# A change to a kernel

A Trainium2 kernel in Tile for eight cores. Each change is traced through the code before it is run; then its result is given, and at the end why.

## The inputs

From the reference program:

~~~python
D_MODEL = 1024
BATCH = 1
SEQ = 2048
DEPTH = 2
CTX_LEN = 256
GRID_W = 64
Q_BLOCK = 128
ROPE_THETA = 10000.0
EPS = 1e-6
MLA_HEADS = 6
MLA_Q_RANK = 256
MLA_KV_RANK = 128
MLA_NOPE = 64
MLA_ROPE = 32
MLA_V = 64
MLA_WIDTH = MLA_HEADS * MLA_V
GQA_HEADS = 6
GQA_KV_HEADS = 2
GQA_HEAD_DIM = 64
GQA_WIDTH = GQA_HEADS * GQA_HEAD_DIM
CONV_CH = 256
CONV_K = 31
MIX_WIDTH = MLA_WIDTH + GQA_WIDTH + CONV_CH
L_MLA_KV = 0
L_MLA_KR = L_MLA_KV + MLA_KV_RANK
L_GQA_K = L_MLA_KR + MLA_ROPE
L_GQA_V = L_GQA_K + GQA_KV_HEADS * GQA_HEAD_DIM
KV_COLS = L_GQA_V + GQA_KV_HEADS * GQA_HEAD_DIM
OFF_MLA_Q = 0
OFF_KV = OFF_MLA_Q + MLA_Q_RANK
OFF_GQA_Q = OFF_KV + KV_COLS
OFF_CONV = OFF_GQA_Q + GQA_WIDTH
OFF_GATE = OFF_CONV + 2 * CONV_CH
IN_COLS = OFF_GATE + MIX_WIDTH
kernel_name = "hybrid_mla_gqa_conformer_dit"
_drawn_inputs = setup_float32
def setup_float32(seed: int = 0) -> dict:
    key = jax.random.key(0)
    ks = jax.random.split(key, 24)
    f32 = jnp.float32
    nrm = lambda k, shape, s: jax.random.normal(k, shape, f32) * s
    L, D = DEPTH, D_MODEL
    return {
        'x': nrm(ks[0], (BATCH, SEQ, D), 1.0),
        'c': nrm(ks[1], (BATCH, D), 1.0),
        'ctx': nrm(ks[2], (BATCH, CTX_LEN, D), 1.0),
        'c_ctx': nrm(ks[3], (D,), 1.0),
        'norm_w': 1.0 + nrm(ks[4], (L, D), 0.05),
        'w_mod': nrm(ks[5], (L, D, 3 * D), 0.5 * D ** -0.5),
        'b_mod': nrm(ks[6], (L, 3 * D), 0.02),
        'w_in': nrm(ks[7], (L, D, IN_COLS), D ** -0.5),
        'mla_q_norm': 1.0 + nrm(ks[8], (L, MLA_Q_RANK), 0.05),
        'mla_w_uq': nrm(ks[9], (L, MLA_Q_RANK, MLA_HEADS * (MLA_NOPE + MLA_ROPE)), MLA_Q_RANK ** -0.5),
        'mla_kv_norm': 1.0 + nrm(ks[10], (L, MLA_KV_RANK), 0.05),
        'mla_w_ukv': nrm(ks[11], (L, MLA_KV_RANK, MLA_HEADS * (MLA_NOPE + MLA_V)), MLA_KV_RANK ** -0.5),
        'gqa_q_norm': 1.0 + nrm(ks[12], (L, GQA_HEAD_DIM), 0.05),
        'gqa_k_norm': 1.0 + nrm(ks[13], (L, GQA_HEAD_DIM), 0.05),
        'conv_dw_w': nrm(ks[14], (L, CONV_K, CONV_CH), CONV_K ** -0.5),
        'conv_dw_b': nrm(ks[15], (L, CONV_CH), 0.02),
        'conv_ln_w': 1.0 + nrm(ks[16], (L, CONV_CH), 0.05),
        'conv_ln_b': nrm(ks[17], (L, CONV_CH), 0.02),
        'conv_pw_w': nrm(ks[18], (L, CONV_CH, CONV_CH), CONV_CH ** -0.5),
        'conv_pw_b': nrm(ks[19], (L, CONV_CH), 0.02),
        'w_out': nrm(ks[20], (L, MIX_WIDTH, D), MIX_WIDTH ** -0.5),
        'final_norm_w': 1.0 + nrm(ks[21], (D,), 0.05),
    }
def setup_float32(seed=0):
    import zlib
    import numpy as np
    out = dict(_drawn_inputs(seed))
    spreads = {}
    factors = {'ctx': 8.0,
     'c_ctx': 7.48,
     'norm_w': 8.0,
     'b_mod': 6.087,
     'mla_q_norm': 8.0,
     'mla_w_uq': 4.122,
     'mla_kv_norm': 8.0,
     'gqa_q_norm': 8.0,
     'gqa_k_norm': 8.0,
     'conv_dw_b': 8.0,
     'conv_ln_w': 8.0,
     'conv_ln_b': 8.0,
     'conv_pw_b': 8.0}
    for name, (base, spread) in spreads.items():
        noise = np.random.default_rng([zlib.crc32(name.encode()), seed]).standard_normal(out[name].shape)
        drawn = base * np.exp(spread * noise) if base else spread * noise
        out[name] = __import__('jax').numpy.asarray(drawn.astype(out[name].dtype))
    for name, factor in factors.items():
        out[name] = (out[name] * factor).astype(out[name].dtype)
    return out
def setup_inputs():
    return {k: jnp.asarray(v).astype(jnp.bfloat16) for k, v in setup_float32(0).items()}
~~~

## The kernel

This version passes the check below. Parts that the changes do not touch are left out, as marked.

~~~python
import numpy as np
import concourse.bass as bass
from concourse import mybir
from concourse.masks import make_identity
F32, F16, BF16 = mybir.dt.float32, mybir.dt.float16, mybir.dt.bfloat16
AF, ALU, AX = mybir.ActivationFunctionType, mybir.AluOpType, mybir.AxisListType
ALL = ("core_a", "core_b", "hbm")
GROUPS = [list(range(8))]
EPS = 1e-6
KONE = 64.0
def input_shard_spec():
    return {
# ... lines 13 to 35 left out
TILES = [(0, 128), (128, 128), (256, 32)]
def kernel(tc, ins, outs):
    nc = tc.nc
    out = outs[0]
    V, S, P, T, SY = nc.vector, nc.scalar, nc.gpsimd, nc.tensor, nc.sync
    pid = nc.partition_id()
    from contextlib import ExitStack
    es = ExitStack()
    with es:
        cst = es.enter_context(tc.sbuf_pool(name="cst", bufs=1))
        wp = es.enter_context(tc.sbuf_pool(name="wp", bufs=1))
        st = es.enter_context(tc.sbuf_pool(name="st", bufs=2))
        kp = es.enter_context(tc.sbuf_pool(name="kp", bufs=2))
        dr = es.enter_context(tc.tile_pool(name="dr", bufs=1, space=bass.MemoryType.DRAM))
        pp = es.enter_context(tc.psum_pool(name="pp", bufs=2))
        cnt = [0]
        def ps_mm(dtype=F32, free=512):
            cnt[0] += 1
            return pp.tile([128, free], dtype, name=f"mm{cnt[0]}", tag="mm", bufs=4)
        def ps_big():
            cnt[0] += 1
            return pp.tile([128, 1024], F32, name=f"big{cnt[0]}", tag="big")
        def ps_o(dtype=F32, free=512):
            cnt[0] += 1
            return pp.tile([128, free], dtype, name=f"po{cnt[0]}", tag="mm", bufs=4)
# ... lines 61 to 73 stand in the diff
                slot, size, bufs = SLOT[tag]
                es_ = mybir.dt.size(dtype)
                free = int(np.prod(shape[1:]))
                t = st.tile([128, size // es_], dtype, name=f"{tag}{cnt[0]}", tag=slot, bufs=bufs)
                v = t[0:shape[0], 0:free]
                if len(shape) == 3:
                    v = v.rearrange("p (a b) -> p a b", b=shape[2])
                return v
            return st.tile(shape, dtype, name=f"{tag}{cnt[0]}", tag=tag, bufs=bufs)
        id32 = cst.tile([128, 128], F32, name="id32")
        id16 = cst.tile([128, 128], F16, name="id16")
        idb = cst.tile([128, 128], BF16, name="idb")
        make_identity(nc, id32[:])
        V.tensor_copy(id16[:], id32[:])
        V.tensor_copy(idb[:], id32[:])
        mhalf = cst.tile([128, 16], F32, name="mhalf")
        V.memset(mhalf[:], -0.5)
        vec = cst.tile([102, 128], BF16, name="vec")
        row = {}
        at = 0
        for nm, n in (("c", 8), ("c_ctx", 8), ("norm_w", 16), ("b_mod", 48), ("mla_q_norm", 4),
                      ("mla_kv_norm", 2), ("conv_dw_b", 4), ("conv_ln_w", 4), ("conv_ln_b", 4), ("conv_pw_b", 4)):
            ap = ins[nm]
            flat = ap[:] if len(ap.shape) == 1 else ap[:, :].flatten()
            S.dma_start(out=vec[at:at + n, :], in_=flat.rearrange("(r p) -> r p", p=128))
            row[nm] = at
            at += n
        dww = cst.tile([124, 128], BF16, name="dww")
        S.dma_start(out=dww[:], in_=ins["conv_dw_w"][:, :, :].flatten().rearrange("(r p) -> r p", p=128))
        wmt = wp.tile([128, 8, 1024], BF16, name="wmt", tag="w_out", bufs=1)
        wm = [wmt[:].rearrange("p a b -> p (a b)")[:, l * 3072:(l + 1) * 3072].rearrange("p (k n) -> p k n", k=8) for l in range(2)]
        for l in range(2):
            SY.dma_start(out=wm[l], in_=ins["w_mod"][l, :, :].rearrange("(k p) n -> p k n", p=128))
        x = [cst.tile([n, 1024], F32, name=f"x{i}") for i, (o, n) in enumerate(TILES)]
        xb = [stile([n, 1024], BF16, f"xb{i}", bufs=1) for i, (o, n) in enumerate(TILES)]
        SY.dma_start(out=xb[0][:], in_=ins["x"][0, 0:128, :])
        SY.dma_start(out=xb[1][:], in_=ins["x"][0, 128:256, :])
        SY.dma_start(out=xb[2][:], in_=ins["ctx"][0, :, :])
        WG = ((256, 672), (1056, 1184, 1312, 1440), (1184, 1312, 1440, 1568), (0, 256), (672, 1056),
              (1568, 1952), (1952, 2336), (2336, 2592))
        def load_weights(l):
            src = ins["w_in"][l, :, :].rearrange("(k p) n -> p k n", p=128)
            wmap = {}
# ... lines 117 to 123 stand in the diff
                        wmap[a, b] = (w, at_ - a)
                        at_ += b - a
            def get(k, a, b):
                for (x0, x1), (w, sh) in wmap.items():
# ... lines 128 to 139 stand in the diff
        def load_wout(l):
            wo = wp.tile([128, 8, 1024], BF16, name=f"wo{l}", tag="w_out", bufs=1)
            SY.dma_start(out=wo[:], in_=ins["w_out"][l, :, :].rearrange("(k p) n -> p k n", p=128))
            return wo
        wts = load_weights(0)
        rope = cst.tile([128, 3, 192], F32, name="rope")
        rtab = nc.inline_tensor(_rope_tables(), name="rope_tab")
        P.dma_start(out=rope[:], in_=rtab[bass.ds(pid * 3, 3), :, :].rearrange("t p f -> p t f"))
# ... lines 148 to 155 stand in the diff
        pv = ps_mm(BF16, 1024)
        T.transpose(pv[:, 0:102], vec[:], idb[0:102, 0:102])
        V.tensor_copy(VT[:], pv[:, 0:102])
        DWT = cst.tile([128, 2, 31, 2], F32, name="DWT")
        pv = ps_mm(BF16, 1024)
        T.transpose(pv[:, 0:124], dww[:], idb[0:124, 0:124])
        V.tensor_scalar(DWT[:].rearrange("p l t c -> p (l t c)"), pv[:, 0:124], 0.5, None, op0=ALU.mult)
        cc = VT[:, 0:16]
        th = cst.tile([128, 16], F32, name="cth")
        S.activation(th[:], cc, AF.Tanh, scale=0.5)
        sc = cst.tile([128, 16], F32, name="csc")
        V.scalar_tensor_tensor(sc[:], th[:], 1.0, cc, op0=ALU.add, op1=ALU.mult)
        V.tensor_scalar(sc[:], sc[:], 0.5, None, op0=ALU.mult)
        s4 = cst.tile([128, 8, 4], F16, name="s4")
        scv = sc[:].rearrange("p (s k) -> p k s", s=2)
        V.tensor_copy(s4[:, :, 0:2], scv)
        V.tensor_tensor(s4[:, :, 2:4], scv, s4[:, :, 0:2], op=ALU.subtract)
        modS = cst.tile([128, 3, 2, 2], F32, name="modS")
        modR = cst.tile([128, 8, 12], F32, name="modR")
        for l in range(2):
            pm = ps_mm()
            for j in range(3):
                for k in range(8):
                    T.matmul(pm[:, j * 4:j * 4 + 4], wm[l][:, k, j * 128:(j + 1) * 128], s4[:, k, :],
# ... lines 180 to 183 left out
            V.tensor_tensor(modS[:, :, l, :], pmv[:, :, 2:4], tmpm[:], op=ALU.add)
        def allgather(dst, src, pattern):
            with tc.collective(replica_groups=GROUPS, shared_outs=[dst], sems=1) as cc_:
                (recv,) = cc_.sems
                inc = cc_.remote_dma_broadcast_einops(dst, src, remote_sem=recv, repeat=pattern)
                cc_.wait_inc(recv, inc, acquire=[dst])
        allgather(modR[:], modS[:].rearrange("p j l s -> p (j l s)"), "R p f -> S p R f")
        MB = cst.tile([128, 24, 2, 2], F32, name="MB")
        modv = modR[:].rearrange("p r (j l s) -> p (r j) l s", j=3, l=2)
        bm = VT[:, row["b_mod"]:row["b_mod"] + 48].rearrange("p (l k) -> p k l", l=2)
        for s in range(2):
            V.tensor_tensor(MB[:, :, :, s], modv[:, :, :, s], bm, op=ALU.add)
        G = cst.tile([128, 2, 2, 8], F32, name="G")
        for l in range(2):
            for s in range(2):
                V.scalar_tensor_tensor(G[:, l, s, :], MB[:, 8:16, l, s], 1.0,
                                       VT[:, row["norm_w"] + 8 * l: row["norm_w"] + 8 * l + 8],
                                       op0=ALU.add, op1=ALU.mult)
        def gate_bcast(l, s):
            gb = stile([128, 1024], F32, f"gb{s}", bufs=1)
            for hh in range(2):
                pg = ps_mm()
                for j in range(4):
                    gc = stile([128, 128], F32, "gcol")
                    V.tensor_copy(gc[:], MB[:, 16 + hh * 4 + j, l, s:s + 1].broadcast_to([128, 128]))
                    T.matmul(pg[:, j * 128:(j + 1) * 128], gc[:], id32[:], start=True, stop=True)
                S.copy(gb[:, hh * 512:(hh + 1) * 512], pg[:])
            return gb
        def rstd_of(ss, n, w, scale):
            ms = stile([128, 8], F32, "ms")
            rs = stile([128, 8], F32, "rs")
            P.tensor_scalar(ms[0:n, 0:w], ss, scale, EPS, op0=ALU.mult, op1=ALU.add)
            P.tensor_tensor(rs[0:n, 0:w], ms[0:n, 0:w], mhalf[0:n, 0:w], op=ALU.pow)
            return rs[0:n, 0:w]
        negX = [cst.tile([128, 97], F16, name=f"negX{i}") for i in range(4)]
        for z in negX:
            P.memset(z[:], 0.0)
        nx = [0]
        HR = cst.tile([128, 10, 120], F16, name="HR")
        P.memset(HR[:], 0.0)
        def layer(l, wts):
            w, uq, ukv, pw = wts
            last = l == 1
# ... lines 227 to 256 stand in the diff
                gw = gqw[:, j, l, :]
                for i in range(3):
                    V.scalar_tensor_tensor(tab[:, i, 0, :], rope[:, i, 64:128], f, gw, op0=ALU.mult, op1=ALU.mult)
                    sv = rope[:, i, 128:192].rearrange("p (a h f) -> p a h f", a=2, h=2)
                    gv = gw.rearrange("p (a h f) -> p a h f", a=2, h=2)
                    ov = tab[:, i, 1, :].rearrange("p (a h f) -> p a h f", a=2, h=2)
                    for q in range(2):
                        V.scalar_tensor_tensor(ov[:, :, q, :], sv[:, :, q, :], f, gv[:, :, 1 - q, :],
                                               op0=ALU.mult, op1=ALU.mult)
            def do_rope(src, n, nh, d, ct, stb, tag):
                A = stile([128, 6, 64], F32, "ropeA")
                B = stile([128, 6, 64], F32, "ropeB")
# ... lines 269 to 279 stand in the diff
                for k in range(8):
# ... lines 281 to 356 stand in the diff
            VX = cst.tile([128, 8, 1040], F16, name=f"VX{l}", tag="VX")
            VC = cst.tile([128, 1040], F16, name=f"VC{l}", tag="VC")
            for q in range(parts):
                allgather(KD[q][:, :, :], KS[q][:].rearrange("p h t -> p (h t)"), "R p f -> S p R f")
            allgather(VX[:], VS[:].rearrange("p a h d -> p (a h d)"), "R p f -> S p R f")
            allgather(VC[:], VCS[:].rearrange("p a h d -> p (a h d)"), "R p f -> S (R p) f")
            ntok = 256 if last else 288
            YC = stile([128, 2, 348], F16, "YC", bufs=1)
            if not last:
                P.memset(YC[:], 0.0)
            HB = stile([128, 2, 4, 15], F16, "HB", bufs=1)
            if last:
                P.memset(HB[:], 0.0)
            def chmajor(ps, a):
# ... lines 371 to 377 stand in the diff
                S.activation(th[:, 0:ntok], pg[:, 0:ntok], AF.Tanh, scale=0.5)
                V.scalar_tensor_tensor(YC[:, c, 15:271], th[:, 0:256], 1.0, pa[:, 0:256], op0=ALU.add, op1=ALU.mult)
                if not last:
                    V.scalar_tensor_tensor(YC[:, c, 301:333], th[:, 256:288], 1.0, pa[:, 256:288], op0=ALU.add, op1=ALU.mult)
            P.tensor_copy(HB[:, :, 0, :], YC[:, :, 15:30])
            P.tensor_copy(HB[:, :, 1, :], YC[:, :, 256:271])
            if not last:
                P.tensor_copy(HB[:, :, 2, :], YC[:, :, 301:316])
                P.tensor_copy(HB[:, :, 3, :], YC[:, :, 318:333])
# ... lines 387 to 434 stand in the diff
            nwts = None if last else load_weights(1)
            CV = stile([128, 2, 318], F32, "CV", bufs=1)
            for c in range(2):
                V.tensor_copy(YC[:, c, 0:15], HR[:, bass.ds(pid, 1), c * 60 + 15:c * 60 + 30].rearrange("p a t -> p (a t)"))
                V.tensor_copy(YC[:, c, 271:286], HR[:, bass.ds(pid + 2, 1), c * 60:c * 60 + 15].rearrange("p a t -> p (a t)"))
                if not last:
                    V.tensor_copy(YC[:, c, 286:301], HR[:, bass.ds(pid, 1), c * 60 + 45:c * 60 + 60].rearrange("p a t -> p (a t)"))
                    V.tensor_copy(YC[:, c, 333:348], HR[:, bass.ds(pid + 2, 1), c * 60 + 30:c * 60 + 45].rearrange("p a t -> p (a t)"))
            wd = 256 if last else 318
            def conv_tap(c, t):
                dst = CV[:, c, 0:wd]
                src = YC[:, c, t:t + wd]
                wt = DWT[:, l, t, c:c + 1]
                if t == 0:
                    bcol = row["conv_dw_b"] + 2 * l + c
                    V.tensor_scalar(dst, src, wt, VT[:, bcol:bcol + 1], op0=ALU.mult, op1=ALU.add)
                else:
                    V.scalar_tensor_tensor(dst, src, wt, dst, op0=ALU.mult, op1=ALU.add)
            taps = [(c, t) for c in range(2) for t in range(31)]
            yT = gT
            def conv_rest():
                cT = stile([128, 2, 288], F16, "cT", bufs=1)
                for i, (o, n) in enumerate(TILES[0:2] if last else TILES):
                    co = o if i < 2 else 286
                    pt = ps_mm()
                    for c in range(2):
                        T.transpose(pt[0:n, c * 128:(c + 1) * 128], CV[:, c, co:co + n], id32[:])
# ... lines 462 to 465 left out
                    rs = rstd_of(mv[0:n, 1:2], n, 1, 1.0)
                    z = stile([128, 256], F32, "z")
                    V.tensor_scalar(z[0:n], pt[0:n, 0:256], mv[0:n, 0:1], rs, op0=ALU.subtract, op1=ALU.mult)
                    pt2 = ps_mm()
                    for c in range(2):
                        T.transpose(pt2[:, c * 128:c * 128 + n], z[0:n, c * 128:(c + 1) * 128], id32[0:n, 0:n])
                    for c in range(2):
                        zz = stile([128, 128], F32, "zz")
                        lw, lb = row["conv_ln_w"] + 2 * l + c, row["conv_ln_b"] + 2 * l + c
                        V.tensor_scalar(zz[:, 0:n], pt2[:, c * 128:c * 128 + n], VT[:, lw:lw + 1], VT[:, lb:lb + 1],
                                        op0=ALU.mult, op1=ALU.add)
                        th = stile([128, 288], F32, "th")
                        S.activation(th[:, 0:n], zz[:, 0:n], AF.Tanh, scale=0.5)
                        V.scalar_tensor_tensor(cT[:, c, o:o + n], th[:, 0:n], 1.0, zz[:, 0:n], op0=ALU.add, op1=ALU.mult)
                hb = stile([128, 2], F32, "hb")
                V.tensor_scalar(hb[:], VT[:, row["conv_pw_b"] + 2 * l:row["conv_pw_b"] + 2 * l + 2], 0.5, None, op0=ALU.mult)
                for m in range(2):
                    pc = ps_mm()
                    for c in range(2):
                        T.matmul(pc[:, 0:ntok], pw[:, c, m * 128:(m + 1) * 128], cT[:, c, 0:ntok], start=(c == 0), stop=(c == 1))
                    tmp = stile([128, 288], F32, "th")
                    S.activation(tmp[:, 0:ntok], pc[:, 0:ntok], AF.Identity, bias=hb[:, m:m + 1], scale=0.25)
                    V.tensor_tensor(yT[:, 6 + m, 0:ntok], tmp[:, 0:ntok], gT[:, 6 + m, 0:ntok], op=ALU.mult)
            KT, KC = {}, {}
            def load_k(kh):
# ... lines 491 to 502 stand in the diff
            O = {}
            def new_o():
                for i, (o, n) in enumerate(TILES):
                    O[i] = stile([n, 2, 64], F16, f"O{i}")
            def finish_pair(j):
                for i, (o, n) in enumerate(TILES[0:2] if last else TILES):
                    pt = ps_o(F16, 1024)
                    T.transpose(pt[:, 0:n], O[i][:].rearrange("p h d -> p (h d)"), id16[0:n, 0:n])
                    V.tensor_tensor(yT[:, j, o:o + n], pt[:, 0:n], gT[:, j, o:o + n], op=ALU.mult)
            def kvh(h):
                return h if h < 6 else 6 + (h - 6) // 3
            def neg_row(h, mx, n, o, width):
                z = negX[nx[0] % 4]
                nx[0] += 1
                m1 = stile([128, 1], F32, "m1", bufs=4)
                V.tensor_reduce(m1[0:n], mx, axis=AX.X, op=ALU.max, negate=True)
# ... lines 519 to 537 stand in the diff
                kt = KT[kh][a_]
                if c < 16:
                    return kt[0:rows, c // 2, (c % 2) * 128:(c % 2) * 128 + 128]
                a = c - 16
                return KC[kh, a_][0:rows, a, :, :].rearrange("p r t -> p (r t)")
            def vchunk(c, kh):
                if c < 16:
                    b = (c % 2) * 520 + kh * 65
                    return VX[:, c // 2, b:b + 65]
                b = (c - 16) * 520 + kh * 65
                return VC[:, b:b + 65]
# ... lines 549 to 555 stand in the diff
                kt = KT[kvh(h)]
                pts = []
                for g in range(0, 18, 4):
                    m = min(4, 18 - g)
                    ps = ps_big()
                    for c in range(m):
                        st_mm(ps[:, c * 256:(c + 1) * 256], kt, g + c, h, 0, 256)
                    if g % 8 == 0:
                        pt = stile([128, 8, 256], BF16, "pt")
                        pts.append(pt)
                    S.activation(pt[:, g % 8:g % 8 + m, :].rearrange("p a b -> p (a b)"), ps[:, 0:m * 256], AF.Exp)
                po = ps_o()
                for c in range(18):
                    for t in range(2):
                        T.matmul(po[:, t * 65:(t + 1) * 65], pts[c // 8][:, c % 8, t * 128:(t + 1) * 128],
                                 vchunk(c, kvh(h)), start=(c == 0 and t == 0), stop=(c == 17 and t == 1),
                                 skip_group_check=True)
                rz = stile([128, 2], F32, "rz")
                V.reciprocal(rz[:], po[:, 0:130].rearrange("p (t d) -> p t d", t=2)[:, :, 64])
                for t in range(2):
                    V.tensor_scalar(O[t][:, h % 2, :], po[:, t * 65:t * 65 + 64], rz[:, t:t + 1], 0.5, op0=ALU.mult, op1=ALU.mult)
# ... lines 577 to 583 stand in the diff
                    st_mm(ps[:, a * 32:(a + 1) * 32], kt, 16 + a, h, 256, 32)
                pt = stile([128, 64], BF16, "ptc")
                S.activation(pt[:], ps[:, 0:64], AF.Exp)
                po = ps_o()
                for a in range(2):
                    T.matmul(po[0:32, 0:65], pt[:, a * 32:(a + 1) * 32], vchunk(16 + a, kvh(h)), start=(a == 0), stop=(a == 1))
                rz = stile([128, 2], F32, "rz")
                V.reciprocal(rz[0:32, 0:1], po[0:32, 64:65])
                V.tensor_scalar(O[2][:, h % 2, :], po[0:32, 0:64], rz[0:32, 0:1], 0.5, op0=ALU.mult, op1=ALU.mult)
            order = list(range(12))
# ... lines 594 to 596 left out
            for idx, h in enumerate(order):
# ... lines 598 to 604 left out
                if not last:
# ... lines 606 to 612 left out
            for i, (o, n) in enumerate(TILES[0:2] if last else TILES):
                if i != 1:
                    gb = gate_bcast(l, 0 if i < 2 else 1)
                for a in (0, 512):
                    ps = ps_mm()
                    for k in range(8):
                        T.matmul(ps[0:n, :], yT[:, k, o:o + n], wo[:, k, a:a + 512], start=(k == 0), stop=(k == 7))
                    tmp = stile([128, 512], F32, "otmp")
                    V.tensor_tensor(tmp[0:n], ps[0:n, :], gb[0:n, a:a + 512], op=ALU.mult)
                    P.tensor_tensor(x[i][:, a:a + 512], x[i][:, a:a + 512], tmp[0:n], op=ALU.add)
# ... lines 623 to 632 stand in the diff
        od = dr.tile([8, 128, 2048], BF16, name="od")
        allgather(od[:, :, :], ob[:].rearrange("p i f -> p (i f)"), "R p f -> S R p f")
        for r in range(8):
            SY.dma_start(out=out[0, r * 256:(r + 1) * 256, :].rearrange("(i p) f -> p i f", p=128),
                         in_=od[r, :, :].rearrange("p (i f) -> p i f", i=2))
~~~

## The check

Each version is built for the chip and then run in the instruction-level simulator with its race detector on. The run must end, and the outputs must be finite and agree with the reference within bounds. A version can fail by a data race, a semaphore race, a deadlock, NaN or inf, wrong values, a read of memory that it has not written, or a refusal by the build. The simulator fills memory that was never written with NaN and refuses most reads of bytes that still belong to an earlier tile. Tile gives a tile its slot at its first write; tiles of one tag take their slots in the order in which the code first writes them, while other ready work may be reordered; a deadlock over slots is found when the kernel is built. The race detector takes semaphore waits and drains, with what follows from them, as order. Queue order serves between TensorE's matmuls and transposes, except in the row-tile case below; on another engine it does not order a compute instruction's write after an earlier compute instruction's read, whatever the distance. It also counts as data races, when nothing orders them, two engines on one PSUM bank and 32-partition quadrant, reads included; two matmuls from different row tiles of one tiling mode into one bank and quadrant; and two Pool instructions in which different Q7 cores both read or both write the same 16 partitions, the cores being counted from each operand's start partition. A wait on an engine's compute instruction covers its earlier compute instructions. Most reads of SBUF or PSUM bytes last written under another tensor's name are refused, padding included.

## Change 1, to the kernel above

~~~diff
--- before.py
+++ after.py
@@ -61,13 +61,14 @@
         SLOT = {}
         for nm in ("xhat", "xb0", "xb1", "xb2", "gb0", "gb1", "ob"):
             SLOT[nm] = ("big4", 4096, 3)
-        for nm in ("kv", "sq", "qb", "sqq", "q32", "ropeA", "ropeB", "gq", "gk", "h32", "otmp", "cx", "c32", "z"):
-            SLOT[nm] = ("mid", 2560, 5)
+        for nm in ("kv", "sq", "qb", "sqq", "q32", "ropeA", "ropeB", "gq", "gk", "h32", "otmp", "cx", "c32", "z", "junk"):
+            SLOT[nm] = ("mid", 2560, 8)
         for nm in ("th", "zz"):
-            SLOT[nm] = ("sm", 1152, 3)
+            SLOT[nm] = ("sm", 1280, 4)
         for nm in ("h0", "h1", "KS0", "KS1", "pt"):
             SLOT[nm] = ("A", 4608, 5)
-        SLOT["stg0"] = SLOT["stg1"] = ("stg", 3072, 2)
+        SLOT["stg0"] = SLOT["stg1"] = ("stg", 1536, 6)
+        SLOT["fw"] = ("big4", 4096, 3)
         def stile(shape, dtype, tag, bufs=None):
             cnt[0] += 1
             if tag in SLOT:
@@ -117,7 +118,7 @@
             def load_in(gs):
                 for gi in gs:
                     g = WG[gi]
-                    w = wp.tile([128, 8, 416], BF16, name=f"w{l}_{gi}", tag="w_in", bufs=4)
+                    w = wp.tile([128, 8, 416], BF16, name=f"w{l}_{gi}", tag="w_in", bufs=3)
                     at_ = 0
                     for a, b in zip(g[::2], g[1::2]):
                         SY.dma_start(out=w[:, :, at_:at_ + b - a], in_=src[:, :, a:b])
@@ -128,12 +129,12 @@
                     if x0 <= a and b <= x1:
                         return w[:, k, a + sh:b + sh]
                 assert 0, (a, b)
-            load_in((0, 1, 2, 3))
+            load_in((0, 1, 2))
             uq = wp.tile([128, 2, 576], BF16, name=f"uq{l}", tag="uq", bufs=1)
             SY.dma_start(out=uq[:], in_=ins["mla_w_uq"][l, :, :].rearrange("(k p) n -> p k n", p=128))
             ukv = wp.tile([128, 768], BF16, name=f"ukv{l}", tag="ukv", bufs=1)
             SY.dma_start(out=ukv[:], in_=ins["mla_w_ukv"][l, :, :])
-            load_in((4, 5, 6, 7))
+            load_in((3, 4, 5, 6, 7))
             pw = wp.tile([128, 2, 256], BF16, name=f"pw{l}", tag="pw", bufs=2)
             SY.dma_start(out=pw[:], in_=ins["conv_pw_w"][l, :, :].rearrange("(k p) n -> p k n", p=128))
             return get, uq, ukv, pw
@@ -148,8 +149,6 @@
         gqw = cst.tile([128, 2, 2, 64], BF16, name="gqw")
         for j, nm in enumerate(("gqa_q_norm", "gqa_k_norm")):
             P.dma_start(out=gqw[:, j, :, :], in_=ins[nm][:, :].partition_broadcast(128))
-        fw = cst.tile([128, 1024], BF16, name="fw")
-        P.dma_start(out=fw[:], in_=ins["final_norm_w"][:].partition_broadcast(128))
         for i, (o, n) in enumerate(TILES):
             V.tensor_copy(x[i][:], xb[i][:])
         VT = cst.tile([128, 102], F32, name="VT")
@@ -227,30 +226,32 @@
             hilo = l == 0
             parts = 2 if hilo else 1
             hh = [stile([128, 8, 288], F16, f"h{i}", bufs=1) for i in range(parts)]
+            xhs = []
             for i, (o, n) in enumerate(TILES):
-                s = 0 if i < 2 else 1
-                junk = stile([128, 1024], F32, "xhat")
-                ss = stile([128, 1], F32, "ss")
+                junk = stile([128, 1024], BF16, "junk", bufs=1)
+                ss = stile([128, 1], F32, "ss", bufs=3)
                 S.activation(junk[0:n, :], x[i][:], AF.Square, accum_out=ss[0:n, :])
                 rs = rstd_of(ss[0:n, :], n, 1, 1.0 / 1024)
                 xh = stile([128, 1024], F32, "xhat")
                 V.tensor_scalar(xh[0:n, :], x[i][:], rs, None, op0=ALU.mult)
-                for g in range(2):
-                    pt = ps_mm()
-                    for j in range(4):
-                        k = g * 4 + j
-                        T.transpose(pt[:, j * n:(j + 1) * n], xh[0:n, k * 128:(k + 1) * 128], id32[0:n, 0:n])
-                    h32 = stile([128, 4, 128], F32, "h32")
-                    for j in range(4):
-                        k = g * 4 + j
-                        S.activation(hh[0][:, k, o:o + n], pt[:, j * n:(j + 1) * n], AF.Identity,
+                xhs.append(xh)
+            for k in range(8):
+                pt = ps_mm()
+                for i, (o, n) in enumerate(TILES):
+                    T.transpose(pt[:, o:o + n], xhs[i][0:n, k * 128:(k + 1) * 128], id32[0:n, 0:n])
+                for s, o, n in ((0, 0, 256), (1, 256, 32)):
+                    if hilo or k % 2 == 0:
+                        S.activation(hh[0][:, k, o:o + n], pt[:, o:o + n], AF.Identity,
                                      bias=MB[:, k, l, s:s + 1], scale=G[:, l, s, k:k + 1])
-                        if hilo:
-                            V.tensor_scalar(h32[:, j, 0:n], pt[:, j * n:(j + 1) * n], G[:, l, s, k:k + 1],
-                                            MB[:, k, l, s:s + 1], op0=ALU.mult, op1=ALU.add)
-                    if hilo:
-                        V.tensor_tensor(hh[1][:, g * 4:g * 4 + 4, o:o + n], h32[:, :, 0:n],
-                                        hh[0][:, g * 4:g * 4 + 4, o:o + n], op=ALU.subtract)
+                    else:
+                        V.tensor_scalar(hh[0][:, k, o:o + n], pt[:, o:o + n], G[:, l, s, k:k + 1],
+                                        MB[:, k, l, s:s + 1], op0=ALU.mult, op1=ALU.add)
+                if hilo:
+                    h32 = stile([128, 288], F32, "h32")
+                    for s, o, n in ((0, 0, 256), (1, 256, 32)):
+                        V.tensor_scalar(h32[:, o:o + n], pt[:, o:o + n], G[:, l, s, k:k + 1],
+                                        MB[:, k, l, s:s + 1], op0=ALU.mult, op1=ALU.add)
+                    (P if k % 4 == 3 else V).tensor_tensor(hh[1][:, k, :], h32[:], hh[0][:, k, :], op=ALU.subtract)
             Cq = stile([128, 3, 2, 64], F32, "Cq", bufs=1)
             Ck = stile([128, 3, 2, 64], F32, "Ck", bufs=1)
             for tab, j, f in ((Cq, 0, 0.125), (Ck, 1, 1.0)):
@@ -269,11 +270,13 @@
                 Av, Bv = A[0:n, 0:nh, 0:d], B[0:n, 0:nh, 0:d]
                 ctb = ct.unsqueeze(1).broadcast_to([n, nh, d])
                 V.tensor_tensor(Av, src, ctb, op=ALU.mult)
-                for a in range(2):
-                    for q in range(2):
-                        lo, lo2 = a * d // 2 + q * d // 4, a * d // 2 + (1 - q) * d // 4
-                        V.tensor_tensor(Bv[:, :, lo:lo + d // 4], src[:, :, lo2:lo2 + d // 4],
-                                        stb[:, lo:lo + d // 4].unsqueeze(1).broadcast_to([n, nh, d // 4]), op=ALU.mult)
+                f = d // 4
+                sv = src.rearrange("p h (a q f) -> p h a q f", a=2, q=2)
+                bv = B[0:n, 0:nh, 0:d].rearrange("p h (a q f) -> p h a q f", a=2, q=2)
+                tv = stb.rearrange("p (a q f) -> p a q f", a=2, q=2)
+                for q in range(2):
+                    V.tensor_tensor(bv[:, :, :, q, :], sv[:, :, :, 1 - q, :],
+                                    tv[:, :, q, :].unsqueeze(1).broadcast_to([n, nh, 2, f]), op=ALU.mult)
                 V.tensor_tensor(Av, Av, Bv, op=ALU.add)
                 return Av
             def inproj(ps, o, n, a, b, k_parts):
@@ -281,76 +284,100 @@
                     for q in range(k_parts):
                         T.matmul(ps, hh[q][:, k, o:o + n], w(k, a, b), start=(k == 0 and q == 0),
                                  stop=(k == 7 and q == k_parts - 1))
-            def normT(src_ps, n, nk, rs, gname, grow, o, gscale):
+            def normT(src, n, nk, rs, grow, gscale, res):
                 xh = stile([128, 256], F32, "cx")
-                V.tensor_scalar(xh[0:n, 0:nk * 128], src_ps, rs, None, op0=ALU.mult)
+                V.tensor_scalar(xh[0:n, 0:nk * 128], src, rs, None, op0=ALU.mult)
+                yield
                 pt = ps_mm()
                 for j in range(nk):
                     T.transpose(pt[:, j * n:(j + 1) * n], xh[0:n, j * 128:(j + 1) * 128], id32[0:n, 0:n])
+                yield
                 c32 = stile([128, 2, 128], F32, "c32")
-                chi = stile([128, 2, 128], F16, "chi")
-                clo = stile([128, 2, 128], F16, "clo")
+                chi = stile([128, 2, 128], F16, "chi", bufs=3)
+                clo = stile([128, 2, 128], F16, "clo", bufs=3) if hilo else None
                 for j in range(nk):
                     gcol = VT[:, grow + j:grow + j + 1]
                     V.tensor_scalar(c32[:, j, 0:n], pt[:, j * n:(j + 1) * n], gcol, gscale, op0=ALU.mult, op1=ALU.mult)
                 S.copy(chi[:, 0:nk, 0:n], c32[:, 0:nk, 0:n])
                 if hilo:
                     V.tensor_tensor(clo[:, 0:nk, 0:n], c32[:, 0:nk, 0:n], chi[:, 0:nk, 0:n], op=ALU.subtract)
-                return [chi, clo][0:parts]
-            def split(dst, src, sl, bcast=None):
+                res.extend([chi, clo][0:parts])
+                yield
+            def split(dst, src, sl):
                 S.copy(dst[0][sl], src)
                 if hilo:
                     V.tensor_tensor(dst[1][sl], src, dst[0][sl], op=ALU.subtract)
-            def heads_T(stg, dst, n, o, nh):
+            def heads_T(stg, dst, n, o, h0, nh, rows):
                 for q in range(parts):
-                    for h0 in range(0, nh, 6 if nh == 12 else 8):
-                        m = min(6 if nh == 12 else 8, nh - h0)
-                        pt = ps_o(F16, 1024)
-                        for h in range(m):
-                            T.transpose(pt[0:97, h * n:(h + 1) * n], stg[q][0:n, h0 + h, 0:97], id16[0:n, 0:n])
-                        S.copy(dst[q][0:97, h0:h0 + m, o:o + n],
-                               pt[0:97, 0:m * n].rearrange("p (h n) -> p h n", h=m))
+                    r = rows[q]
+                    pt = ps_mm(F16, 1024)
+                    for h in range(nh):
+                        T.transpose(pt[0:r, h * n:(h + 1) * n], stg[q][0:n, h, 0:r], id16[0:n, 0:n])
+                    (S.copy if q == 0 else V.tensor_copy)(dst[q][0:r, h0:h0 + nh, o:o + n],
+                                                          pt[0:r, 0:nh * n].rearrange("p (h n) -> p h n", h=nh))
+            def interleave(gens):
+                gens = list(gens)
+                while gens:
+                    for g in list(gens):
+                        try:
+                            next(g)
+                        except StopIteration:
+                            gens.remove(g)
             KS = [stile([97, 8, 288], F16, f"KS{i}", bufs=1) for i in range(parts)]
             VS = stile([128, 2, 8, 65], F16, "VS", bufs=1)
             VCt = stile([32, 8, 65], F16, "VCt", bufs=1)
             VCS = stile([16, 2, 8, 65], F16, "VCS", bufs=1)
-            for i, (o, n) in enumerate(TILES):
+            P.memset(VS[:, :, :, 64:65], 1.0)
+            P.memset(VCt[:, :, 64:65], 1.0)
+            def kv_chain(i):
+                o, n = TILES[i]
                 ps = ps_mm()
                 inproj(ps[0:n, 0:416], o, n, 256, 672, parts)
                 kv = stile([128, 416], F32, "kv")
                 S.copy(kv[0:n, :], ps[0:n, 0:416])
+                yield
                 sq = stile([128, 416], F32, "sq")
-                ss = stile([128, 8], F32, "kss")
+                ss = stile([128, 8], F32, "kss", bufs=3)
                 V.tensor_tensor(sq[0:n, 0:288], kv[0:n, 0:288], kv[0:n, 0:288], op=ALU.mult)
                 V.tensor_reduce(ss[0:n, 0:1], sq[0:n, 0:128], axis=AX.X, op=ALU.add)
                 V.tensor_reduce(ss[0:n, 1:3], sq[0:n, 160:288].rearrange("p (g d) -> p g d", g=2), axis=AX.X, op=ALU.add)
                 V.tensor_scalar(ss[0:n, 1:3], ss[0:n, 1:3], 2.0, None, op0=ALU.mult)
                 rs = rstd_of(ss[0:n, 0:3], n, 3, 1.0 / 128)
-                ct = normT(kv[0:n, 0:128], n, 1, rs[:, 0:1], "mla_kv_norm", row["mla_kv_norm"] + l, o, 1.0)
-                pk = ps_big()
-                for a in (0, 512):
+                yield
+                ct = []
+                yield from normT(kv[0:n, 0:128], n, 1, rs[:, 0:1], row["mla_kv_norm"] + l, 1.0, ct)
+                pks = []
+                for g in range(2):
+                    pk = ps_mm()
                     for q in range(parts):
-                        b = min(768, a + 512)
-                        T.matmul(pk[0:n, a:b], ct[q][:, 0, 0:n], ukv[:, a:b], start=(q == 0), stop=(q == parts - 1))
-                stg = [stile([128, 12, 128], F16, f"stg{q}") for q in range(parts)]
-                P.memset(stg[0][0:n, 0:8, 64:97], 0.0)
-                P.memset(stg[0][0:n, 0:8, 96:97], KONE)
-                if hilo:
-                    P.memset(stg[1][0:n, 0:8, 64:97], 0.0)
-                pkv = pk[0:n, 0:768].rearrange("p (h d) -> p h d", h=6)
-                split(stg, pkv[:, :, 0:64], (slice(0, n), slice(0, 6), slice(0, 64)))
+                        T.matmul(pk[0:n, 0:384], ct[q][:, 0, 0:n], ukv[:, g * 384:(g + 1) * 384], start=(q == 0), stop=(q == parts - 1))
+                    pks.append(pk[0:n, 0:384].rearrange("p (h d) -> p h d", h=3))
                 vdst = VS[:, i, :, :] if i < 2 else VCt[:]
-                S.copy(vdst[:, 0:6, 0:64], pkv[:, :, 64:128])
+                stg = [stile([128, 6, 128], F16, f"stg{q}") for q in range(parts)]
+                P.memset(stg[0][0:n, :, 96:97], KONE)
+                for g in range(2):
+                    split(stg, pks[g][:, :, 0:64], (slice(0, n), slice(g * 3, g * 3 + 3), slice(0, 64)))
+                    S.copy(vdst[:, g * 3:g * 3 + 3, 0:64], pks[g][:, :, 64:128])
                 P.tensor_copy(vdst[:, 6:8, 0:64], kv[0:n, 288:416].rearrange("p (g d) -> p g d", g=2))
-                P.memset(vdst[:, :, 64:65], 1.0)
                 kr = do_rope(kv[0:n, 128:160].unsqueeze(1), n, 1, 32, rope[0:n, i, 0:32], rope[0:n, i, 32:64], "kr")
                 split(stg, kr.broadcast_to([n, 6, 32]), (slice(0, n), slice(0, 6), slice(64, 96)))
+                yield
+                heads_T(stg, KS, n, o, 0, 6, (97, 96))
+                yield
+                stg = [stile([128, 6, 128], F16, f"stg{q}") for q in range(parts)]
+                P.memset(stg[0][0:n, 0:2, 64:96], 0.0)
+                P.memset(stg[0][0:n, 0:2, 96:97], KONE)
                 gk = stile([128, 2, 64], F32, "gk")
                 V.tensor_tensor(gk[0:n], kv[0:n, 160:288].rearrange("p (g d) -> p g d", g=2),
                                 rs[:, 1:3].unsqueeze(2).broadcast_to([n, 2, 64]), op=ALU.mult)
                 gr = do_rope(gk[0:n], n, 2, 64, Ck[0:n, i, 0, :], Ck[0:n, i, 1, :], "gk")
-                split(stg, gr, (slice(0, n), slice(6, 8), slice(0, 64)))
-                heads_T(stg, KS, n, o, 8)
+                split(stg, gr, (slice(0, n), slice(0, 2), slice(0, 64)))
+                yield
+                heads_T(stg, KS, n, o, 6, 2, (97, 64))
+            if hilo:
+                P.memset(KS[1][64:97, 6:8, :], 0.0)
+                P.memset(KS[1][96:97, :, :], 0.0)
+            interleave(kv_chain(i) for i in range(3))
             SY.dma_start(out=VCS[:, 0, :, :], in_=VCt[0:16])
             SY.dma_start(out=VCS[:, 1, :, :], in_=VCt[16:32])
             KD = [dr.tile([97, 8, 8 * 288], F16, name=f"KD{l}_{q}") for q in range(parts)]
@@ -371,7 +398,8 @@
                 for k in range(8):
                     T.matmul(ps, w(k, a, a + 128), hh[0][:, k, 0:ntok], start=(k == 0), stop=(k == 7))
             for c in range(2):
-                pa, pg = ps_mm(), ps_mm()
+                pb = ps_big()
+                pa, pg = pb[:, 0:512], pb[:, 512:1024]
                 chmajor(pg[:, 0:ntok], 1312 + c * 128)
                 chmajor(pa[:, 0:ntok], 1056 + c * 128)
                 th = stile([128, 288], F32, "th")
@@ -387,48 +415,60 @@
             allgather(HR[:, 1:9, :], HB[:].rearrange("p c s t -> p (c s t)"), "R p f -> S p R f")
             gT = stile([128, 8, 288], F16, "gT", bufs=1)
             def gates(j):
-                pg = ps_mm()
+                pg = ps_big()
                 chmajor(pg[:, 0:ntok], 1568 + j * 128)
                 th = stile([128, 288], F32, "th")
                 S.activation(th[:, 0:ntok], pg[:, 0:ntok], AF.Tanh, scale=0.5)
                 V.scalar_tensor_tensor(gT[:, j, 0:ntok], th[:, 0:ntok], 1.0, pg[:, 0:ntok], op0=ALU.add, op1=ALU.mult)
-            QS = [stile([97, 12, 288], F16, f"QS{i}", bufs=1) for i in range(parts)]
-            for i, (o, n) in enumerate(TILES[0:2] if last else TILES):
-                ps = ps_big()
-                inproj(ps[0:n, 0:256], o, n, 0, 256, parts)
-                inproj(ps[0:n, 512:896], o, n, 672, 1056, parts)
+            QS = [stile([128, 12, 288], F16, f"QS{i}", bufs=1) for i in range(parts)]
+            def q_chain(i):
+                o, n = TILES[i]
                 qb = stile([128, 640], F32, "qb")
-                S.copy(qb[0:n, 0:256], ps[0:n, 0:256])
-                S.copy(qb[0:n, 256:640], ps[0:n, 512:896])
+                for a, b, w0 in ((0, 256, 0), (256, 640, 416)):
+                    ps = ps_mm()
+                    inproj(ps[0:n, 0:b - a], o, n, a + w0, b + w0, parts)
+                    S.copy(qb[0:n, a:b], ps[0:n, 0:b - a])
+                yield
                 sq = stile([128, 640], F32, "sqq", bufs=1)
-                ss = stile([128, 8], F32, "kss")
+                ss = stile([128, 8], F32, "kss", bufs=3)
                 V.tensor_tensor(sq[0:n, :], qb[0:n, :], qb[0:n, :], op=ALU.mult)
                 V.tensor_reduce(ss[0:n, 0:1], sq[0:n, 0:256], axis=AX.X, op=ALU.add)
                 V.tensor_reduce(ss[0:n, 1:7], sq[0:n, 256:640].rearrange("p (g d) -> p g d", g=6), axis=AX.X, op=ALU.add)
                 V.tensor_scalar(ss[0:n, 1:7], ss[0:n, 1:7], 4.0, None, op0=ALU.mult)
                 rs = rstd_of(ss[0:n, 0:7], n, 7, 1.0 / 256)
-                ct = normT(qb[0:n, 0:256], n, 2, rs[:, 0:1], "mla_q_norm", row["mla_q_norm"] + 2 * l, o, 96.0 ** -0.5)
-                pq = ps_big()
+                yield
+                ct = []
+                yield from normT(qb[0:n, 0:256], n, 2, rs[:, 0:1], row["mla_q_norm"] + 2 * l, 96.0 ** -0.5, ct)
+                q32 = stile([128, 6, 96], F32, "q32")
                 for g in range(2):
+                    pq = ps_mm()
                     for k in range(2):
                         for q in range(parts):
-                            T.matmul(pq[0:n, g * 512:g * 512 + 288], ct[q][:, k, 0:n], uq[:, k, g * 288:(g + 1) * 288],
+                            T.matmul(pq[0:n, 0:288], ct[q][:, k, 0:n], uq[:, k, g * 288:(g + 1) * 288],
                                      start=(k == 0 and q == 0), stop=(k == 1 and q == parts - 1))
-                q32 = stile([128, 6, 96], F32, "q32")
-                for g in range(2):
-                    S.copy(q32[0:n, g * 3:g * 3 + 3, :], pq[0:n, g * 512:g * 512 + 288].rearrange("p (h d) -> p h d", h=3))
-                stg = [stile([128, 12, 128], F16, f"stg{q}") for q in range(parts)]
-                for q in range(parts):
-                    P.memset(stg[q][0:n, :, 64:97], 0.0)
+                    S.copy(q32[0:n, g * 3:g * 3 + 3, :], pq[0:n, 0:288].rearrange("p (h d) -> p h d", h=3))
+                yield
+                stg = [stile([128, 6, 128], F16, f"stg{q}") for q in range(parts)]
                 split(stg, q32[0:n, :, 0:64], (slice(0, n), slice(0, 6), slice(0, 64)))
                 qr = do_rope(q32[0:n, :, 64:96], n, 6, 32, rope[0:n, i, 0:32], rope[0:n, i, 32:64], "qr")
                 split(stg, qr, (slice(0, n), slice(0, 6), slice(64, 96)))
+                yield
+                heads_T(stg, QS, n, o, 0, 6, (96, 96))
+                yield
+                stg = [stile([128, 6, 128], F16, f"stg{q}") for q in range(parts)]
+                P.memset(stg[parts - 1][0:n, :, 64:96], 0.0)
                 gq = stile([128, 6, 64], F32, "gq")
                 V.tensor_tensor(gq[0:n], qb[0:n, 256:640].rearrange("p (g d) -> p g d", g=6),
                                 rs[:, 1:7].unsqueeze(2).broadcast_to([n, 6, 64]), op=ALU.mult)
                 gr = do_rope(gq[0:n], n, 6, 64, Cq[0:n, i, 0, :], Cq[0:n, i, 1, :], "gq")
-                split(stg, gr, (slice(0, n), slice(6, 12), slice(0, 64)))
-                heads_T(stg, QS, n, o, 12)
+                split(stg, gr, (slice(0, n), slice(0, 6), slice(0, 64)))
+                if hilo:
+                    S.copy(stg[0][0:n, :, 64:128], gr)
+                yield
+                heads_T(stg, QS, n, o, 6, 6, (128, 96) if hilo else (96,))
+            if hilo:
+                P.memset(QS[1][96:97, 0:6, :], 0.0)
+            interleave(q_chain(i) for i in range(2 if last else 3))
             for j in range(8):
                 gates(j)
             wo = load_wout(l)
@@ -491,12 +531,20 @@
                 if kh in KT or kh > 7:
                     return
                 r = []
+                gqa2 = hilo and kh >= 6
                 for q in range(parts):
                     cnt[0] += 1
-                    kt = kp.tile([97, 8, 288], F16, name=f"kt{cnt[0]}", tag=f"kt{q}", bufs=2)
-                    SY.dma_start(out=kt[:], in_=KD[q][:, :, kh * 288:(kh + 1) * 288])
-                    kc = kp.tile([97, 2, 8, 16], F16, name=f"kc{cnt[0]}", tag=f"kc{q}", bufs=2)
-                    P.tensor_copy(kc[:], kt[:, :, 256:288].rearrange("p r (a t) -> p a r t", a=2))
+                    kt = kp.tile([128, 8, 288], F16, name=f"kt{cnt[0]}", tag=f"kt{q}", bufs=2)
+                    cols = slice(kh * 288, (kh + 1) * 288)
+                    if gqa2 and q == 1:
+                        rows = 128
+                        SY.dma_start(out=kt[0:64], in_=KD[0][0:64, :, cols])
+                        SY.dma_start(out=kt[64:128], in_=KD[1][0:64, :, cols])
+                    else:
+                        rows = 97 if q == 0 else 96
+                        SY.dma_start(out=kt[0:rows], in_=KD[q][0:rows, :, cols])
+                    kc = kp.tile([128, 2, 8, 16], F16, name=f"kc{cnt[0]}", tag=f"kc{q}", bufs=2)
+                    P.tensor_copy(kc[0:rows], kt[0:rows, :, 256:288].rearrange("p r (a t) -> p a r t", a=2))
                     r.append(kt)
                     KC[kh, q] = kc
                 KT[kh] = r
@@ -519,19 +567,20 @@
                 V.tensor_scalar(z[0:n, 96:97], m1[0:n], 1.0 / KONE, None, op0=ALU.mult)
                 pr = ps_mm()
                 T.matmul(pr[0:97, 0:n], z[0:n, :], id16[0:n, 0:n], start=True, stop=True)
-                V.tensor_copy(QS[0][96:97, h, o:o + n], pr[96:97, 0:n])
+                V.tensor_copy(QS[1 if hilo and h >= 6 else 0][96:97, h, o:o + n], pr[96:97, 0:n])
             def s_pass(h):
                 kt = KT[kvh(h)][0]
+                kr_ = 96 if h < 6 else 64
                 for t in range(2):
                     mx = stile([128, 5], F32, "mx", bufs=4)
-                    q = QS[0][0:96, h, t * 128:(t + 1) * 128]
+                    q = QS[0][0:kr_, h, t * 128:(t + 1) * 128]
                     for p in range(5):
                         ps = ps_mm()
                         if p < 4:
-                            T.matmul(ps[:, :], q, kt[0:96, 2 * p:2 * p + 2, 0:256], start=True, stop=True)
+                            T.matmul(ps[:, :], q, kt[0:kr_, 2 * p:2 * p + 2, 0:256], start=True, stop=True)
                             V.tensor_reduce(mx[:, p:p + 1], ps[:, :], axis=AX.X, op=ALU.max)
                         else:
-                            T.matmul(ps[:, 0:256], q, kt[0:96, :, 256:288], start=True, stop=True)
+                            T.matmul(ps[:, 0:256], q, kt[0:kr_, :, 256:288], start=True, stop=True)
                             V.tensor_reduce(mx[:, p:p + 1], ps[:, 0:256], axis=AX.X, op=ALU.max)
                     neg_row(h, mx[:], 128, t * 128, 5)
             def kchunk(kh, a_, rows, c):
@@ -549,7 +598,7 @@
             def st_mm(ps, kt, c, h, o, n):
                 prods = [(0, 0, 97)]
                 if hilo:
-                    prods += [(0, 1, 97), (1, 0, 96)]
+                    prods = [(0, 1, 96), (1, 0, 96), (0, 0, 97)] if h < 6 else [(1, 0, 128), (0, 1, 97)]
                 for i, (a, b, rows) in enumerate(prods):
                     T.matmul(ps, kchunk(kvh(h), a, rows, c), QS[b][0:rows, h, o:o + n], start=(i == 0), stop=(i == len(prods) - 1))
             def attn(h):
@@ -577,7 +626,8 @@
             def ctx_attn(h):
                 kt = KT[kvh(h)]
                 ps = ps_mm()
-                T.matmul(ps[0:32, 0:256], QS[0][0:96, h, 256:288], kt[0][0:96, :, 256:288], start=True, stop=True)
+                kr_ = 96 if h < 6 else 64
+                T.matmul(ps[0:32, 0:256], QS[0][0:kr_, h, 256:288], kt[0][0:kr_, :, 256:288], start=True, stop=True)
                 neg_row(h, ps[0:32, 0:256], 32, 256, 256)
                 ps = ps_mm()
                 for a in range(2):
@@ -623,10 +673,12 @@
             return nwts
         nw = layer(0, wts)
         layer(1, nw)
+        fw = stile([128, 1024], BF16, "fw")
+        P.dma_start(out=fw[:], in_=ins["final_norm_w"][:].partition_broadcast(128))
         ob = stile([128, 2, 1024], BF16, "ob")
         for i in range(2):
             junk = stile([128, 1024], F32, "xhat")
-            ss = stile([128, 1], F32, "ss")
+            ss = stile([128, 1], F32, "ss", bufs=3)
             S.activation(junk[:], x[i][:], AF.Square, accum_out=ss[:])
             rs = rstd_of(ss[:], 128, 1, 1.0 / 1024)
             V.scalar_tensor_tensor(ob[:, i, :], x[i][:], rs, fw[:], op0=ALU.mult, op1=ALU.mult)
~~~

### Trace

1. Hunks in order.
 - SLOT: `mid` 5→8 buffers, now also `junk`. `sm` 3×1152→4×1280. `stg` 2×3072→6×1536. `fw` joins `big4`.
 - Weights: `w_in` 4→3 buffers, with group 3 loaded after `ukv`. `fw` moves from `cst` to the tail.
 - Layer head: three `xhat` tiles live together. Transposes go per k into one `mm` bank, columns 0:288. `h32` is [128,288]. `hh[1]` is subtracted on P or V.
 - `do_rope`: the four half multiplies become two.
 - `normT`, `kv_chain`, `q_chain` become generators run round-robin by `interleave`. `kss`, `chi`, `clo`, `ss` get `bufs=3`. `heads_T` takes row counts. KS[1] is padded by two Pool memsets.
 - Conv and `gates` use the `big` tag. QS and `kt` have 128 partitions.
 - `load_k`, `neg_row`, `s_pass`, `st_mm`, `ctx_attn`: new packing for GQA heads.
 - Tail: `fw` loaded late, `ss` at 3.

2. Space. The change adds mid 7680, sm 1664, stg 3072, chi and clo 1024, and removes 6656 (`w_in`) and 2048 (`fw`), so about 4.7 KiB net.
 - cst: about 40640 (x 12288, VX 16640, HR 2400, rope 2304, VC 2080, the rest small).
 - wp: 16384+19968+2304+1536+2048 = 42240.
 - kp: 18432+2048 = 20480.
 - st: about 108480 (A 23040, mid 20480, QS 13824, big4 12288, stg 9216, sm 5120, gT 4608, the rest below that).
 - The sum is about 211840, against about 208 KiB left after the DMA scratch, as the Trainium skill's SBUF page gives it. Small tiles' padding takes some of the roughly 1 KB left. The printed lines fit, narrowly; the left-out lines prevent an exact total.

3. Weights with three `w_in` slots. Layer 0 writes groups 0, 1, 2, then 3 in slot order. Group 3 needs one of the three slots to be released, normally that of group 0 (columns 256:672), whose last reader is the kv in-projection, which needs none of the later groups. Groups 4 to 7 follow conv, q and gate reads. Conv reads group 1 (1056:1184 and 1312:1440) and group 2 (1184:1312 and 1440:1568). Group 1's columns cover c=0 and group 2's cover c=1, both before q. No cycle is seen here.

4. Layer head. `xb0..2` hold the three `big4` slots until `V.tensor_copy(x[i][:], xb[i][:])`, then the three `xhat` take them. A `pt` is 288 fp32 = 1152 bytes, inside one bank. Its readers S and V share that bank, but Tile orders same-bank pairs of engines within a tensor. `junk` is bf16 with an fp32 `accum_out` and is never read. `hh[1]` on P reads `h32` and `hh[0]`, both in SBUF, so no Pool operand is in PSUM.

5. The GQA packing. For h≥6, `(1, 0, 128)` multiplies `kt[1]` = [K hi 0:64; K lo 0:64] by QS[0] rows 0:128 = [q hi; q hi], the second half from `S.copy(stg[0][0:n, :, 64:128], gr)`. Then `(0, 1, 97)` takes K hi, zeros at 64:96 and KONE at 96, against q lo, zeros and the negated maximum that `neg_row` now writes to QS[1]. The sum is the three products plus the offset. For h<6, row 96 of QS[0] is written and read as before. In layer 1, `parts - 1` is 0 and the 96 rows plus row 96 match. Every row read has a writer.

6. The KS[1] memsets: `P.memset(KS[1][64:97, 6:8, :], 0.0)` and `P.memset(KS[1][96:97, :, :], 0.0)` share partition 96, heads 6:8. Counted from the start partition, core 2 writes it in the first and core 0 in the second. This is a Pool pair of the listed kind unless a wait lies between them. The printed lines do not show whether Tile puts a wait on a write-after-write on one engine, so it stays a possible race.

7. Slots under `interleave`, kv in layer 0. Three chains advance one yield per round. Live `mid` tiles: round 1 kv0..kv2 (3), round 2 three `sq` (freed by the reduces), round 3 three `cx`. That fits 8, since freed slots are reused. Round 5 takes `c32`, later rounds `ropeA`, `ropeB`, `gk`. The q side peaks at qb 3 + q32 3 + ropeA + ropeB = 8, exactly the count. `stg`: 2 parts × 3 chains = 6, exactly. `chi`, `clo`: 3 each. `mm`: three `pt` between rounds 4 and 5, of 4. These counts close.

8. One tile that lives across yields remains: `rs`. `rstd_of` holds `rs = stile([128, 8], F32, "rs")`, with no bufs. SLOT has no "rs", so `st.tile(..., bufs=bufs)` gets None and the pool default is `st` with `bufs=2`. Is `rs` freed before the third chain needs one?
 - Round 2: chain 0 writes rs0 (slot 0), chain 1 writes rs1 (slot 1), chain 2 wants rs2.
 - rs0 is read in round 3 by `normT(kv[0:n, 0:128], n, 1, rs[:, 0:1], ...)`, and again in round 8 by `rs[:, 1:3].unsqueeze(2).broadcast_to([n, 2, 64])` when `gk` is built. So rs0 is released only after gk0, and rs1 only after gk1.
 - rs2 therefore waits for gk0.

9. Can gk0 run ahead, since other ready work may be reordered? `gk` shares tag `mid` with `cx`, and tiles of one tag are first written in code order. cx2 is first written in round 3, before gk0 in round 8. cx2's first write is `V.tensor_scalar(xh[0:n, 0:nk * 128], src, rs, ...)` with rs2 as its scalar. The circle: rs2 needs a slot from rs0 or rs1; that release needs gk0 or gk1; gk0 must follow cx2; cx2 needs rs2. Nothing breaks it, and eight `mid` slots do not help because the constraint is order, not count. Before the change each tile's chain ran to its end before the next began, so two `rs` were enough.

10. The q chains repeat it. In layer 0 three chains hold `rs` from round 2 to `gq` in round 9, and `gq` is in `mid` after cx2. Layer 1's q side has two chains, but its kv side has three.

11. Tail: `fw`, `ob` and the two `xhat` take `big4` slots, and `ob` and the second `xhat` take those that the first `xhat` and gb0 free. `fw` is written by P before V reads it. No fault there.

12. Weighing: the slot cycle on `rs` is met in layer 0, does not depend on a schedule, and shows while slots are given out at build time. The Pool memset overlap is only possible and would need a run. The forecast is that the build reports a deadlock over the `rs` slots.

Verdict before the run: it deadlocks (chance of passing: 4 in 100).

### Result

The version deadlocked.

~~~text
concourse.bass_interp.DeadlockException: Deadlock detected!
Tile VS786_3824 (needed by I-3827, InstMemset from kernel.py::330) is waiting for a slot of tag 'VS' of pool 'st' (bufs=1); all of that tag's slots are held by VS47_414.
Tile VCt787_3825 (needed by I-3828, InstMemset from kernel.py::331) is waiting for a slot of tag 'VCt' of pool 'st' (bufs=1); all of that tag's slots are held by VCt48_415.
Tile Cq783_3803 (needed by I-3805, InstTensorScalarPtr from kernel.py::260) is waiting for a slot of tag 'Cq' of pool 'st' (bufs=1); all of that tag's slots are held by Cq43_392.
Tile Ck784_3804 (needed by I-3814, InstTensorScalarPtr from kernel.py::260) is waiting for a slot of tag 'Ck' of pool 'st' (bufs=1); all of that tag's slots are held by Ck44_393.
Tile uq1_1299 (needed by I-1300, InstDMACopy from kernel.py::134) is waiting for a slot of tag 'uq' of pool 'wp' (bufs=1); all of that tag's slots are held by uq0_162.
Tile ukv1_1301 (needed by I-1302, InstDMACopy from kernel.py::136) is waiting for a slot of tag 'ukv' of pool 'wp' (bufs=1); all of that tag's slots are held by ukv0_164.
Tile wo1_4378 (needed by I-4379, InstDMACopy from kernel.py::143) is waiting for a slot of tag 'w_out' of pool 'wp' (bufs=1); all of that tag's slots are held by wo0_1289.
Tile gcol729_3605 (needed by I-3606, InstTensorCopy from kernel.py::207) is waiting for a slot of tag 'gcol' of pool 'st' (bufs=2); all of that tag's slots are held by gcol727_3599, gcol728_3602.
Tile rs67_505 (needed by I-507, InstTensorTensor from kernel.py::215) is waiting for a slot of tag 'rs' of pool 'st' (bufs=2); all of that tag's slots are held by rs59_485, rs63_495.
Tile HB853_4060 (needed by I-4061, InstMemset from kernel.py::396) is waiting for a slot of tag 'HB' of pool 'st' (bufs=1); all of that tag's slots are held by HB129_748.
[cut]
~~~

## Trying a fix

Steps 8 and 9: "rs67_505", the third kv chain's scale, finds both `rs` slots held by rs59_485 and rs63_495; the message is cut. Three chains need three slots. Step 6's Pool memsets, whose partition 64 and 96 starts shift the Q7 cores, move to the Vector engine, without overlap.

~~~diff
--- before.py
+++ after.py
@@ -211,5 +211,5 @@
         def rstd_of(ss, n, w, scale):
             ms = stile([128, 8], F32, "ms")
-            rs = stile([128, 8], F32, "rs")
+            rs = stile([128, 8], F32, "rs", bufs=3)
             P.tensor_scalar(ms[0:n, 0:w], ss, scale, EPS, op0=ALU.mult, op1=ALU.add)
             P.tensor_tensor(rs[0:n, 0:w], ms[0:n, 0:w], mhalf[0:n, 0:w], op=ALU.pow)
@@ -376,6 +376,6 @@
                 heads_T(stg, KS, n, o, 6, 2, (97, 64))
             if hilo:
-                P.memset(KS[1][64:97, 6:8, :], 0.0)
-                P.memset(KS[1][96:97, :, :], 0.0)
+                V.memset(KS[1][64:96, 6:8, :], 0.0)
+                V.memset(KS[1][96:97, :, :], 0.0)
             interleave(kv_chain(i) for i in range(3))
             SY.dma_start(out=VCS[:, 0, :, :], in_=VCt[0:16])
@@ -468,5 +468,5 @@
                 heads_T(stg, QS, n, o, 6, 6, (128, 96) if hilo else (96,))
             if hilo:
-                P.memset(QS[1][96:97, 0:6, :], 0.0)
+                V.memset(QS[1][96:97, 0:6, :], 0.0)
             interleave(q_chain(i) for i in range(2 if last else 3))
             for j in range(8):
~~~

With three slots each chain keeps its `rs` until `gk` or `gq`, so cx2 no longer waits for gk0. `ms` and `kss` end within one segment, and `mid`, `stg`, `chi`, `clo` and `mm` stay within their counts. The third `rs` adds only 32 bytes a partition before padding, against a narrow margin. The Vector memsets cover the same bytes, and the Pool compute instructions printed then start at partition 0. A hidden fault in left-out lines remains the main risk. Chance of passing: 80 in 100.

The patched version passed the check.

The pass confirms that three `rs` slots end the deadlock, and that the rest of the change passes together with the moved memsets; the patched version was not run on a chip. Moving the `KS[1]` and `QS[1]` memsets to the Vector engine is a precaution; it gives up doing them on Pool. For this check no other printed place needs mending.

## Why change 1 failed

The deciding rule is given with the check: tiles of one tag are first written in code order, so `gk` cannot pass the third chain's `cx`, whatever slots `mid` has free. The same `rstd_of` lines passed before the change, because `for i, (o, n) in enumerate(TILES):` finished each tile's chain before the next.

On a chip. The build stops while the instructions are being ordered, so no program exists and nothing reaches a chip.

The trace in hindsight. The forecast was right. Step 8 decided it by finding that `rs` has no count and lives across yields; step 9 closed the cycle through tag `mid`.

Step 2 rested partly on left-out lines, and step 3 said only that it saw no cycle. The patched version passes with one more `rs` slot, which settles for this check that the space suffices, and that the three `w_in` slots, the packing of step 5 and the tail hold. Step 6's suspicion, the two `KS[1]` memsets on partition 96, is not what stopped the first run, which ended in the build; the patched version no longer has them on Pool.

To carry over. When a per-tile loop becomes interleaved generators, list every tile held across a yield, including those made in helpers with the pool's default count, and compare its slot count with the number that all chains hold at once. Where there are too few slots, check whether the last reader that would free one must follow, by data, by the order of a shared tag, by another slot it needs or by any other fixed order, the write that waits for it; without such a circle the later chain only waits.
